# A change to a kernel

A Trainium2 kernel in raw Bass. Each change is traced through the code before it is run; then its result is given, and at the end why.

## The inputs

From the reference program:

~~~python
D_MODEL = 1024
BATCH = 1
SEQ = 256
DEPTH = 2
HEAD_DIM = 64
BRANCH_WIDTH = D_MODEL
N_BRANCH = 3
SSM_INNER = BRANCH_WIDTH
SSM_HEAD_DIM = 64
SSM_HEADS = SSM_INNER // SSM_HEAD_DIM
SSM_GROUPS = 4
SSM_HEADS_PER_GROUP = SSM_HEADS // SSM_GROUPS
SSM_STATE = 128
SSM_CONV_DIM = SSM_INNER + 2 * SSM_GROUPS * SSM_STATE
CONV_WIDTH = 4
SSD_CHUNK = 128
SWA_HEADS = BRANCH_WIDTH // HEAD_DIM
SWA_KV_HEADS = 4
SWA_GROUP = SWA_HEADS // SWA_KV_HEADS
SWA_WINDOW = 128
SWA_BLOCK = 128
FOX_HEADS = BRANCH_WIDTH // HEAD_DIM
FOX_BLOCK = 128
ROPE_THETA = 10000.0
NORM_EPS = 1e-6
IN_SIZES = (SSM_CONV_DIM, SSM_INNER, SSM_HEADS,
            SWA_HEADS * HEAD_DIM, SWA_KV_HEADS * HEAD_DIM, SWA_KV_HEADS * HEAD_DIM, BRANCH_WIDTH,
            FOX_HEADS * HEAD_DIM, FOX_HEADS * HEAD_DIM, FOX_HEADS * HEAD_DIM, FOX_HEADS, BRANCH_WIDTH,
            N_BRANCH * D_MODEL)
N_IN = sum(IN_SIZES)
DEPTH_2 = 1
MEM_LEN = 256
SSM_WIDTH = 512
SSM_GROUP = 16
SSM_STATE_2 = 64
def setup_inputs(seed=0):
    out = dict(first_inputs(seed))
    for name, value in second_inputs(seed + 1).items():
        if name != "x":
            out[name + "_2"] = value
    return out
def setup_inputs(seed=0):
    import zlib
    import numpy as np
    out = dict(_drawn_inputs(seed))
    spreads = {}
    factors = {'sinks': 3.731,
     'g_mem_2': 8.0,
     'lam_re_2': 64.0,
     'log_dt_2': 173.504,
     'c_im_2': 28.816,
     'g_q_2': 26.126,
     'g_k_2': 35.378,
     'g_qm_2': 6.594,
     'g_km_2': 7.961,
     'b_group_2': 52.976,
     'b_expert_2': 36.951,
     'lam_im_2': 8.0,
     'b_re_2': 8.0,
     'b_im_2': 8.0,
     'c_re_2': 8.0,
     'w_glu_2': 4.385,
     'g_ffn_2': 6.909}
    for name, (base, spread) in spreads.items():
        noise = np.random.default_rng([zlib.crc32(name.encode()), seed]).standard_normal(out[name].shape)
        drawn = base * np.exp(spread * noise) if base else spread * noise
        out[name] = __import__('jax').numpy.asarray(drawn.astype(out[name].dtype))
    for name, factor in factors.items():
        out[name] = (out[name] * factor).astype(out[name].dtype)
    return out
~~~

## The kernel

This version passes the check below. Parts that the changes do not touch are left out, as marked.

~~~python
from contextlib import ExitStack
from dataclasses import dataclass
import itertools
import numpy as np
import concourse.bass as bass
from concourse import mybir
F32 = mybir.dt.float32
F32R = mybir.dt.float32r
BF16 = mybir.dt.bfloat16
I32 = mybir.dt.int32
ALU = mybir.AluOpType
ACT = mybir.ActivationFunctionType
AX = mybir.AxisListType.X
ADD, SUB, MUL, MAX, MIN = ALU.add, ALU.subtract, ALU.mult, ALU.max, ALU.min
P = 128
D = 1024
S = 256
T = S // P
# ... lines 19 to 26 left out
PK = 2
CH = 512
# ... lines 29 to 43 left out
EXP, FF = 32, 512
NGRP, EPG = 4, 8
BLOCK_RANK = [0, 0, 1, 1, 2, 3, 4, 5, 6, 2] + list(range(7, EXP))
BLOCK_SKIP = [0, P, 0, P, 0, 0, 0, 0, 0, P] + [0] * (EXP - 7)
BLOCKS = len(BLOCK_RANK)
PAIRED = [min(S, 2 * S // (r + 1)) - skip <= P // 2 for r, skip in zip(BLOCK_RANK, BLOCK_SKIP)]
SLOTS = 2 * S
SLOT_QUARTERS = SLOTS // 256
LAST_START = [SLOTS - (P // 2 if paired else P) for paired in PAIRED]
UNITS_OF = 12
N_UNITS = UNITS_OF * BLOCKS
# ... lines 55 to 69 left out
    for _ in range(head):
# ... lines 71 to 77 left out
    for _ in main:
        pass
def run(steps):
    for _ in steps:
# ... lines 82 to 85 left out
        for _ in range(pieces):
            next(main)
    for _ in main:
        pass
def idle(n):
    for _ in range(n):
# ... lines 92 to 97 left out
    def __call__(self, sem, by=1):
        self.n[sem.name] = self.n.get(sem.name, 0) + by
        return self.n[sem.name]
class Own:
    def __init__(self, engine, sem):
        self.engine, self.sem, self.n = engine, sem, {}
        self.last = None
    def did(self, inst, sem=None, value=None):
        sem = self.sem if sem is None else sem
        if value is None:
            value = self.n.get(sem.name, 0) + 1
        self.n[sem.name] = value
        inst.then_inc(sem, 1)
        self.last = (sem, value)
    def prev(self):
        sem, value = self.last
        self.engine.wait_ge(sem, value)
class Banks:
    def __init__(self, slots):
        self.slots, self.at = slots, 0
    def turn(self):
        self.at += 1
        return self.slots[(self.at - 1) % len(self.slots)]
# ... lines 121 to 152 left out
def build(nc, d, out):
    ctx = ExitStack()
    with ctx:
        starts = {}
        def sb(name, cols, dt=F32):
            starts[name] = -(-nc.sbuf_base // 32) * 32
            return ctx.enter_context(nc.sbuf_tensor(name, [P, cols], dt))
        def over_tile(name, cols, tile, skip=0, dt=F32R):
            return nc.alloc_sbuf_tensor_at(name, [P, cols], dt, offset=starts[tile] + 4 * skip)
        def sem(name):
            return ctx.enter_context(nc.semaphore(name))
        own_act, own_dve, own_pool = sem("act"), sem("dve"), sem("pool")
        in_ident, in_consts, in_cols, in_rows, in_mem, in_pos = (sem("in_" + n) for n in ("ident", "consts", "cols", "rows", "mem", "pos"))
        in_x = [sem(f"in_x{i}") for i in range(2)]
        in_rows2, in_final, in_glu, in_router, stored = (sem(n) for n in ("in_rows2", "in_final", "in_glu", "in_router", "stored"))
# ... lines 168 to 173 left out
        full = [sem(f"full{i}") for i in range(8)]
        drained = [sem(f"drained{i}") for i in range(8)]
# ... lines 176 to 186 left out
        turns_made, turned_abs, table_made = sem("turns_made"), sem("turned_abs"), sem("table_made")
        quarter_scaled, quarter_used, x_final = sem("quarter_scaled"), sem("quarter_used"), sem("x_final")
        in_moe = [sem(f"in_moe{i}") for i in range(6)]
        m_hi, m_lo, m_used = sem("m_hi_made"), sem("m_lo_made"), sem("m_used")
# ... lines 191 to 196 stand in the diff
        small_cols = sb("small_cols", d["cols"].shape[1])
        x_t = sb("x", T * D)
        h_hi, h_lo = sb("h_hi", KD * S, F32R), sb("h_lo", KD * S, F32R)
        y_hi, y_lo = sb("y_hi", KD * S, F32R), sb("y_lo", KD * S, F32R)
        merged = sb("merged", T * D)
        R = [sb(f"r{i}", T * D) for i in range(11)]
# ... lines 203 to 208 left out
        scratch = [sb(f"scratch{i}", CH) for i in range(4)]
# ... lines 210 to 214 left out
        bank_all = ctx.enter_context(nc.psum_tensor("bank", [P, 8 * CH], F32))
        banks = [bank_all[:, i * CH:(i + 1) * CH] for i in range(8)]
        ident, upto, ones_gt = consts[:, 0:128], consts[:, 128:256], consts[:, 256:512]
# ... lines 218 to 225 left out
        x3, m3 = tok(x_t[:, :]), tok(merged[:, :])
# ... lines 227 to 266 left out
        top1, top2, hot1, hot2, tot, key_1, key_2 = stat(T), stat(T), stat(T * EPG), stat(T * EPG), stat(T), stat(T), stat(T)
# ... lines 268 to 433 left out
        ht = [tok(over_tile(f"ht_{n}", T * D, f"r{2 + i}")[:, :]) for i, n in enumerate(("hi", "lo"))]
        xs = tuple(by_k(over_tile(f"xs_{n}", KD * SLOTS, f"r{4 + 2 * j}")[:, :], KD) for j, n in enumerate(("hi", "lo")))
# ... lines 436 to 443 left out
        hid = [R[1][:, i * FF:(i + 1) * FF] for i in range(2)]
        def apart(ap, k):
            return ap.rearrange("p (c k) -> p k c", k=k)
        hid_t = [(over_tile(f"hid_hi{i}", FF, "r1", D + i * FF), over_tile(f"hid_lo{i}", FF, "r0", i * FF)) for i in range(2)]
# ... lines 448 to 453 stand in the diff
        y_out = [merged[:, i * D:(i + 1) * D] for i in range(2)]
        slots = over_tile("slots", T * SLOTS, "scratch0")[:, :].rearrange("p (t s) -> p t s", t=T)
        router = by_k(R[1][:, 0:KD * (NGRP + EXP)], KD)
        gain_row = R[1][:, D:2 * D]
# ... lines 458 to 466 left out
        position = bias_rows[1][:, 240:244]
        start_f, before, beyond = (bias_rows[1][:, 248 + 36 * i:248 + 36 * i + BLOCKS] for i in range(3))
        key_col, rank_col, count_col, offset_col = (bias_rows[1][0:EXP, 460 + i:461 + i] for i in range(4))
        expert_i = bias_rows[1][:, 464:464 + BLOCKS].bitcast(I32)
        offset_all, count_all = (bias_rows[0][:, c:c + BLOCKS] for c in (304, 172))
# ... lines 472 to 477 left out
        counting = consts[:, CH:2 * CH]
# ... lines 479 to 481 left out
        def halves(n):
            hi, lo = w_halves[n % 4]
            _, cols, k = pieces[n]
            return tuple(a[:, 0:k * cols].rearrange("p (k n) -> p k n", k=k) for a in (hi, lo))
        def raw_of(n):
            c = (n % 6) * PK * CH
            _, cols, k = pieces[n]
            return w_raw[:, c:c + k * cols].rearrange("p (k n) -> p k n", k=k)
        acc, used_at, last_pv = {}, {}, {}
# ... lines 491 to 500 left out
        def tensor_program(e):
# ... lines 502 to 505 left out
            def take(ring, key):
                b = ring.turn()
                uses[b] += 1
                if uses[b] > 1:
                    e.wait_ge(drained[b], uses[b] - 1)
                acc[key] = (b, uses[b])
                return b, banks[b]
            def await_drained(key):
                b, n = acc[key]
                e.wait_ge(drained[b], n)
            def transposes(key, blocks, width=4, first=0):
                for g, b0 in enumerate(range(0, len(blocks), width), first):
# ... lines 518 to 520 left out
                    done.then_inc(full[b], 1)
# ... lines 522 to 562 left out
            def dense(chunks):
                for c in chunks:
# ... lines 565 to 569 left out
                    if c.out == "turned":
# ... lines 571 to 574 left out
                        done.then_inc(full[b], 1)
# ... lines 576 to 578 left out
                    if c.whole:
                        mine = []
                        for i in range(T * c.n_k // PK):
# ... lines 582 to 592 left out
                            if k0 + PK == c.n_k:
                                done.then_inc(full[b], 1)
# ... lines 595 to 608 left out
                    for k0 in range(0, c.n_k, c.pk):
# ... lines 610 to 614 left out
                        ends = k0 + PK == c.n_k
                        for t, (b, bank) in enumerate(got):
# ... lines 617 to 620 left out
                            if ends:
                                done.then_inc(full[b], 1)
# ... lines 623 to 627 left out
            def attention(tag, units, heads, dv, keys_of, products, rest, v_of, p_buf, pT_buf):
                per_bank = min(CH // dv, heads)
                filled = {}
                for i in range(len(units) + 2):
                    if i < len(units):
# ... lines 633 to 635 left out
                        last = [products(h0 + j, t, got[j][1][:, 0:keys], not rest) for j in range(2)]
                        for added in rest:
                            last = [added(h0 + j, t, got[j][1][:, 0:keys]) for j in range(2)]
# ... lines 639 to 808 left out
            def sparse():
# ... lines 810 to 814 left out
                for t in range(T):
                    for par in range(2):
# ... lines 817 to 820 left out
                        done.then_inc(full[b], 1)
# ... lines 822 to 841 left out
            def ssm():
# ... lines 843 to 845 left out
                def inputs(u):
                    k, j2 = divmod(u, 2)
                    e.wait_ge(in_b[k % 2], 32 * (k // 2 + 1))
                    for w in range(2):
# ... lines 850 to 852 left out
                        done.then_inc(full[b], 1)
                def outputs(k):
# ... lines 855 to 861 left out
                    done.then_inc(full[b], 1)
# ... lines 863 to 875 left out
                for k in range(0, 4, 2):
# ... lines 877 to 880 left out
                    done.then_inc(full[b], 1)
# ... lines 882 to 886 left out
            def route_quarter(q):
# ... lines 888 to 894 left out
                if q == 3:
                    done.then_inc(full[b], 1)
# ... lines 897 to 907 left out
            def moe():
                gate_up, down, turned, chosen_banks, misc = Banks([0, 1]), Banks([2, 3]), Banks([4]), Banks([5, 6]), Banks([7])
# ... lines 910 to 921 left out
                e.matmul(bank[0:EXP, 3 * EXP:3 * EXP + 1], m1, ones_bf[:, 0:1], start=False, stop=True).then_inc(full[b], 1)
                e.wait_ge(order_in, 4)
                b, bank = take(turned, ("order",))
                e.matmul(bank[:, 0:EXP + 3 * BLOCKS], ones[0:EXP, :], order_cols, start=True, stop=True).then_inc(full[b], 1)
                def select(q, f, ring=chosen_banks):
# ... lines 927 to 932 left out
                    done.then_inc(full[b], 1)
                def turn_hidden(x):
                    await_drained(("up", x))
                    b, bank = take(turned, ("gate_t" if PAIRED[x] else "hid", x))
                    if PAIRED[x]:
                        await_drained(("gate", x))
                        for j, rows_of in enumerate((gate_rows[x % 2], up_rows[x % 2])):
                            if j:
                                done.then_inc(full[b], 1)
                                b, bank = take(chosen_banks, ("up_t", x))
                            for k in range(4):
                                done = e.transpose(bank[:, k * P:(k + 1) * P], rows_of[:, k * P:(k + 1) * P], ident)
                    else:
                        for k in range(4):
                            done = e.transpose(bank[:, k * P:(k + 1) * P], hid[x % 2][:, k * P:(k + 1) * P], ident)
                    done.then_inc(full[b], 1)
                e.wait_ge(slots_ready, 1)
                e.wait_ge(ht_hi_made, 2 * T)
                early = Banks([5, 6, 2, 3, 4, 0, 1])
                for n, f in enumerate(FIRST_FILLS):
                    if n == 2:
                        e.wait_ge(ht_lo_made, 2 * T)
                    select(0, f, early)
                for x in range(BLOCKS + 1):
                    for i in range(units_in(x)):
# ... lines 958 to 963 stand in the diff
                            for f in range(2 * i, 2 * i + 2):
                                await_drained(("xs", 0, f))
                        if 0 < x < BLOCKS and i == 0:
                            e.wait_ge(window_hi, x)
                            e.wait_ge(window_lo, x)
                        if i == units_in(x) - 4 and x:
                            await_drained(("up_t" if PAIRED[x - 1] else "hid", x - 1))
                            got = [take(down, ("down", x - 1, n)) for n in range(2)]
                        if whole_unit(u):
# ... lines 973 to 975 left out
                            for n, (b, bank) in enumerate(got):
                                done = e.matmul(bank[0:P // 2, :], hid_whole[(x - 1) % 2][:, k * P // 2:(k + 1) * P // 2],
                                                raw[:, n * CH:(n + 1) * CH], start=k == 0, stop=k == 3)
                        else:
                            e.wait_ge(m_lo, halved_before[u] + 1)
                            hi, lo = unit_halves(halved_before[u])
                            if x < BLOCKS and i < 8:
                                for j in range(2):
                                    k, cols = 2 * (i % 4) + j, slice(j * FF, (j + 1) * FF)
                                    if PAIRED[x]:
                                        both_halves = windows[x % 2][0][:, k, :]
                                        e.matmul(bank_up[:, :], both_halves, hi[:, cols], start=k == 0, stop=False)
                                        done = e.matmul(bank_up[:, :], both_halves, lo[:, cols], start=False, stop=k == KD - 1)
                                    else:
                                        done = product(bank_up[:, :], tuple(a[:, k, :] for a in stationary(x)), (hi[:, cols], lo[:, cols]), k == 0, k == KD - 1)
                            else:
                                k = i % 4
                                for n, (b, bank) in enumerate(got):
# ... lines 994 to 1000 left out
                                                   (hi[:, n * CH:(n + 1) * CH], lo[:, n * CH:(n + 1) * CH]), k == 0, k == 3)
                        done.then_inc(m_used, 1)
                        if i in fill_steps(x):
                            f = 2 * x + fill_steps(x).index(i)
# ... lines 1005 to 1010 stand in the diff
                e.wait_ge(masks_made, 1)
                weave(dense(L[l]["mamba"]), mamba(l), n_pieces(L[l]["mamba"]), MAMBA)
                weave(dense(L[l]["window"]), window(l), n_pieces(L[l]["window"]), WINDOW)
                weave(dense(L[l]["forget"]), forget(l), n_pieces(L[l]["forget"]), FORGET)
                if l < LAYERS - 1:
                    weave(dense(L[l]["last"]), next_norm(l + 1), n_pieces(L[l]["last"]), NEXT)
                else:
                    weave(dense(L[l]["last"]), prepare(), n_pieces(L[l]["last"]), PREPARE)
# ... lines 1019 to 1025 left out
            weave(dense(e2["last"]), bridge(), n_pieces(e2["last"]), BRIDGE)
            moe()
        @block.vector
        def vector_program(v):
# ... lines 1030 to 1032 left out
            def await_full(key):
                b, n = acc[key]
                v.wait_ge(full[b], n)
                return b, n, banks[b]
            def await_drained(key):
                b, n = acc[key]
                v.wait_ge(drained[b], n)
            def tt(out_, a, b, op, sem=None, value=None):
                o.did(v.tensor_tensor(out_, a, b, op), sem, value)
            def ts(out_, a, s1, s2, op0, op1=None, sem=None, value=None):
                o.did(v.tensor_scalar(out_, a, s1, s2, op0) if op1 is None else v.tensor_scalar(out_, a, s1, s2, op0, op1), sem, value)
            def stt(out_, a, s1, b, op0, op1, sem=None, value=None):
                o.did(v.scalar_tensor_tensor(out_, a, s1, b, op0, op1), sem, value)
# ... lines 1046 to 1069 left out
            def split_half(s, half):
                for j in range(T):
# ... lines 1072 to 1075 left out
                    tt(by_k(scratch[2 + j][:, :], 4), by_k(bank[:, :], 4), bc(small_cols[:, s.col0 + 4 * half:s.col0 + 4 * half + 4], P), MUL, drained[b], n)
# ... lines 1077 to 1092 left out
            def do_split(s):
# ... lines 1094 to 1100 left out
                if s.col0 is None:
                    for g, (hi, lo), k in groups:
                        b, n, bank = await_full(("split", s.tag, g))
                        v.wait_ge(half_made, nx(half_made))
                        tt(lo, by_k(bank[:, 0:w * P], w), hi.bitcast(F32), SUB, drained[b], n)
                    return
                for g in range(len(groups) + 1):
                    if g < len(groups):
# ... lines 1109 to 1112 left out
                        tt(by_k(scratch[2 + g % 2][:, 0:w * P], w), by_k(bank[:, 0:w * P], w), bc(small_cols[:, s.col0 + k:s.col0 + k + w], P), MUL, drained[b], n)
# ... lines 1114 to 1117 left out
            def evict(c, tiles):
                for t in tiles if c.out != "turned" else ():
                    if c.out == "silu":
# ... lines 1121 to 1124 left out
                        stt(c.dst(t), e_t[:, 0:c.n], 1.0, bank[:, 0:c.n], ADD, MUL, drained[b], n)
                    elif c.out == "branch" and c.whole:
# ... lines 1127 to 1129 left out
                        if c.first:
                            stt(c.dst(t), g, 1.0, bank[:, :], ADD, MUL, drained[b], n)
                        else:
                            stt(g, g, 1.0, bank[:, :], ADD, MUL, drained[b], n)
                            o.prev()
                            tt(c.dst(t), c.dst(t), g, ADD, merged_ready)
                    elif c.out == "branch":
                        await_drained(((c.name[0], "gate", c.name[2]), t))
                        b, n, bank = await_full((c.name, t))
                        if c.first:
                            stt(c.dst(t), scratch[2 + t][:, :], 1.0, bank[:, :], ADD, MUL, drained[b], n)
                        else:
                            stt(scratch[2 + t][:, :], scratch[2 + t][:, :], 1.0, bank[:, :], ADD, MUL, drained[b], n)
                            o.prev()
                            tt(c.dst(t), c.dst(t), scratch[2 + t][:, :], ADD, merged_ready)
                    elif c.out == "residual":
# ... lines 1146 to 1148 left out
                        else:
                            stt(c.dst(t), bank[:, :], 0.5, c.dst(t), MUL, ADD, drained[b], n)
# ... lines 1151 to 1459 left out
            def table(half):
# ... lines 1461 to 1470 left out
                for i in range(2):
                    cols = slice(i * D, (i + 1) * D)
# ... lines 1473 to 1574 left out
            def ssm():
# ... lines 1576 to 1613 left out
                def skip(k):
                    b, n, bank = await_full(("ys", k))
                    dcol = small_cols[:, COLS2["d_skip"] + k:COLS2["d_skip"] + k + 1]
                    stt(ysT[:, k, :], uT[:, k, :], dcol, bank[:, 0:S], MUL, ADD, drained[b], n)
# ... lines 1618 to 1659 left out
            def gain_quarter(q):
                half, t = QUARTERS[q]
                await_drained((("out2", half), t))
                cols = slice(half * CH, (half + 1) * CH)
# ... lines 1664 to 1677 left out
            def route():
# ... lines 1679 to 1686 left out
                for t in range(T):
                    stt(lg3[:, t, :], lv[:, t, 0:NGRP], r[:, t:t + 1], b_grp, MUL, ADD)
                    stt(le3[:, t, :], lv[:, t, NGRP:NGRP + EXP], r[:, t:t + 1], b_exp, MUL, ADD, *((drained[b], n) if t == T - 1 else ()))
# ... lines 1690 to 1730 left out
                ts(order_cols[:, 0:EXP], ident[0:EXP, 0:EXP], offset_col, None, MUL, sem=order_in)
# ... lines 1732 to 1737 left out
                tt(tok(place), tok(bank[:, 0:T * EXP]), offset.unsqueeze(1).to_broadcast([P, T, EXP]), ADD, drained[b], n)
                tt(count_all, by_rank[:, EXP + BLOCKS:EXP + 2 * BLOCKS], block_skip, SUB)
                tt(offset_all, by_rank[:, EXP + 2 * BLOCKS:EXP + 3 * BLOCKS], block_skip, ADD, drained[bo], no)
# ... lines 1741 to 1747 left out
            def slots_of(q):
                cols = slice(q * 256, (q + 1) * 256)
                for t in range(T):
                    ts(slots[:, t, cols], counting[:, cols], position[:, t:t + 1], None, ALU.is_equal)
                o.prev()
                for t in range(T):
                    stt(slots[:, t, cols], counting[:, cols], position[:, T + t:T + t + 1], slots[:, t, cols].bitcast(F32), ALU.is_equal, ADD,
                        slots_ready if t == T - 1 else None)
            def starts():
                tt(start_f, offset_all, block_last, MIN)
                o.prev()
                o.did(v.tensor_copy(start_i, start_f), starts_ready)
                tt(before, offset_all, start_f, SUB)
# ... lines 1761 to 1763 left out
                ts(before, before, lane, SKIP, ALU.is_gt, MUL)
                ts(beyond, beyond, lane, SKIP, ALU.is_le, MUL)
                o.prev()
                stt(before, start_f, lane, before, ADD, ADD)
# ... lines 1768 to 1773 stand in the diff
                v.wait_ge(ht_hi_made, q + 1)
                stt(dst[1], src, row_r[:, t:t + 1], dst[0].bitcast(F32), MUL, SUB, ht_lo_made)
            def weights():
                tt(tok(lg), tok(lg), bc(g_gate, NGRP), SUB, soft_in)
                tt(top2, top2, top1, SUB, soft_in)
# ... lines 1779 to 1781 left out
                ts(tot, top2, 1.0, None, ADD)
# ... lines 1783 to 1785 left out
                o.did(v.reciprocal(top1, tot))
                o.prev()
                tt(top2, top2, top1, MUL)
# ... lines 1789 to 1794 left out
            def move_window(x):
# ... lines 1796 to 1800 left out
                if x >= 2:
                    v.wait_ge(m_used, first_unit(x - 2) + 8)
                v.tensor_copy(window_parts(x)[1], xs[1][:, :, bass.DynSlice(start, SLOTS - LAST_START[x])]).then_inc(window_lo, 1)
            def moe():
# ... lines 1805 to 1822 left out
                for x in range(BLOCKS + 1):
                    for i in range(units_in(x)):
                        u = first_unit(x) + i
                        y = x if i == 8 else 0 if (x, i) == (1, 0) else None
                        if y is not None and y < BLOCKS:
# ... lines 1828 to 1830 left out
                            v.wait_ge(m_used, first_unit(y) + 8)
                            if PAIRED[y]:
                                o.did(v.tensor_copy(by_k(up_rows[y % 2], 4), apart(banks[bu][:, :], 4)), drained[bu], nu)
                            else:
                                tt(by_k(hid[y % 2], 4), apart(banks[bu][:, :], 4), by_k(hid[y % 2], 4), MUL, drained[bu], nu)
                        if x and i == (3 if x < BLOCKS else 0):
# ... lines 1837 to 1851 left out
                            else:
                                tt(lo[:, :], bank[:, :], hi[:, :].bitcast(F32), SUB, drained[b], n)
                        for n in halves_due(u):
                            low_half(n)
                        if halves_of and (i == 5 or x == BLOCKS):
                            at, whole, part = halves_of.pop()
                            v.wait_ge(hid_product, sum(PAIRED[:at]))
                            tt(part[1], whole[:, P:2 * P], part[0].bitcast(F32), SUB, hid_halves)
                        if late and late[0][0] <= u:
                            fill(*late.pop(0)[1])
                        if i in fill_steps(x):
                            f = 2 * x + fill_steps(x).index(i)
                            if f % 2:
                                late.append((u + 1, (1, f)))
                        if i == (8 if x else 4) and x + 1 < BLOCKS:
# ... lines 1867 to 1882 stand in the diff
                    split_half(L[l]["h"], 0)
                yield
                split_half(L[l]["h"], 1)
                row_factor()
                yield
                if l == 0:
# ... lines 1889 to 1893 left out
                    o.did(v.tensor_copy(idbf[:, :], ident), masks_made)
                    v.wait_ge(gates_hi, 1)
                    tt(gates_half[1], gates_raw, gates_half[0].bitcast(F32), SUB, gates_lo)
# ... lines 1897 to 1926 left out
        def scalar_program(a):
# ... lines 1928 to 1931 left out
            def await_full(key):
                b, n = acc[key]
                a.wait_ge(full[b], n)
                return b, banks[b]
            def await_drained(key):
                b, n = acc[key]
                a.wait_ge(drained[b], n)
            def feed(upto):
                while n_fed[0] <= min(upto, n_halved - 1):
# ... lines 1941 to 1945 left out
                    a.copy(halves(n)[0], raw_of(n)).then_inc(w_hi, 1)
# ... lines 1947 to 1961 left out
            def split_half(s, half):
                for j in range(T):
                    await_drained(("split", s.tag, 2 * half + j))
                    a.copy(s.pair[0][:, 4 * half:4 * half + 4, j * P:(j + 1) * P], by_k(scratch[2 + j][:, :], 4)).then_inc(half_made, 1)
            def do_split(s):
                w = width_of(s)
                if s.whole:
                    for g, (dst,), k in groups_of(s) if s.col0 is None else ():
                        b, bank = await_full(("split", s.tag, g))
                        if s.scale is None:
                            a.copy(dst, by_k(bank[:, 0:w * P], w)).then_inc(drained[b], 1)
# ... lines 1973 to 1975 left out
                for g, (hi, lo), k in groups_of(s):
                    if s.col0 is None:
                        b, bank = await_full(("split", s.tag, g))
                        a.copy(hi, by_k(bank[:, 0:w * P], w)).then_inc(half_made, 1)
                    else:
                        await_drained(("split", s.tag, g))
                        a.copy(hi, by_k(scratch[2 + g % 2][:, 0:w * P], w)).then_inc(half_made, 1)
            def evict(c, tiles):
                if c.out == "turned":
# ... lines 1985 to 1987 left out
                    a.copy(c.dst, bank[0:c.n, 0:S]).then_inc(drained[b], 1)
                    return
                for t in tiles:
                    if c.out == "plain":
                        b, bank = await_full((c.name, t))
                        if c.whole:
                            a.copy(c.dst(t), bank[:, 0:c.n]).then_inc(drained[b], 1)
# ... lines 1995 to 1997 left out
                    elif c.out == "silu":
# ... lines 1999 to 2001 left out
                        a.activation(scratch[len(silus) % 2][:, 0:c.n], bank[:, 0:c.n], ACT.Tanh, scale=row_h[:, t:t + 1]).then_inc(tanh_made, 1)
# ... lines 2003 to 2006 left out
                    elif c.out == "gate":
# ... lines 2008 to 2012 left out
                        a.activation(scratch[2 + t][:, :], bank[:, :], ACT.Tanh, scale=row_h[:, t:t + 1]).then_inc(drained[b], 1)
# ... lines 2014 to 2036 left out
            def copy_out(key, dst):
                b, bank = await_full(key)
                a.copy(dst, bank).then_inc(drained[b], 1)
            def copy_blocks(key, yT_, n_k):
                w = min(4, n_k)
                for g in range(T * n_k // w):
                    t, k = divmod(g * w, n_k)
                    b, bank = await_full(key + (g,))
                    a.copy(yT_[:, k:k + w, t * P:(t + 1) * P], by_k(bank[:, 0:w * P], w)).then_inc(drained[b], 1)
# ... lines 2046 to 2120 left out
            def window(l):
                b, bank = await_full(("inv", l, 0))
                a.copy(inverse, bank[0:3, 0:S]).then_inc(drained[b], 1)
# ... lines 2124 to 2196 left out
            def fill(q, f):
                b, bank = await_full(("xs", q, f))
                a.copy(xs[0][:, f:f + 2, q * 256:(q + 1) * 256], by_k(bank[:, :], 2)).then_inc(drained[b], 1)
            def move_window(x):
# ... lines 2201 to 2205 left out
                if x >= 2:
                    a.wait_ge(m_used, first_unit(x - 2) + 8)
                a.copy(window_parts(x)[0], xs[0][:, :, bass.DynSlice(start, SLOTS - LAST_START[x])]).then_inc(window_hi, 1)
            def high_half(n):
                u = halved_units[n]
                a.wait_ge(in_moe[load_of(u)[0]], 16 * (load_of(u)[1] + 1))
                if n >= RING:
                    a.wait_ge(m_used, halved_units[n - RING] + 1)
                elif n == 0:
                    await_full(("router",))
                a.copy(unit_halves(n)[0], unit_raw(u)).then_inc(m_hi, 1)
            def copy_quarter(q):
                half, t = QUARTERS[q]
                b, bank = await_full(("split", "ffn", q))
                a.copy(h_all[:, 4 * half:4 * half + 4, t * P:(t + 1) * P], by_k(bank[:, :], 4)).then_inc(drained[b], 1)
# ... lines 2221 to 2239 left out
            def moe():
# ... lines 2241 to 2251 left out
                for x in range(BLOCKS + 1):
                    for i in range(units_in(x)):
                        u = first_unit(x) + i
                        if i == 0 and x >= 2:
                            a.wait_ge(m_used, u)
                            if x >= 4:
                                a.wait_ge(scattered[x % 2], 16 * (x // 2 - 1))
                            for n in range(2):
                                b, _ = acc[("down", x - 2, n)]
                                rows_of = P // 2 if PAIRED[x - 2] else P
                                a.copy(y_out[x % 2][0:rows_of, n * CH:(n + 1) * CH], banks[b][0:rows_of, :]).then_inc(drained[b], 1)
                        if x and i == (3 if x < BLOCKS else 0):
# ... lines 2264 to 2266 left out
                            else:
                                b, bank = await_full(("hid", x - 1))
                                a.copy(hid_t[(x - 1) % 2][0][:, :], bank[:, :]).then_inc(hid_hi_made, 1)
                        for n in halves_due(u):
                            high_half(n)
                        if x and PAIRED[x - 1] and i == (4 if x < BLOCKS else 0):
                            a.wait_ge(hid_done, sum(PAIRED[:x]))
                            a.copy(hid_part[(x - 1) % 2][0], hid_whole[(x - 1) % 2][:, P:2 * P]).then_inc(hid_product, 1)
# ... lines 2275 to 2282 left out
                        if x < BLOCKS and i == 5:
                            b, n = acc[("gate", x)]
                            a.wait_ge(m_used, first_unit(x) + 4)
                            if PAIRED[x]:
                                a.copy(by_k(gate_rows[x % 2], 4), apart(banks[b][:, :], 4)).then_inc(drained[b], 1)
                            else:
                                a.activation(by_k(hid[x % 2], 4), apart(banks[b][:, :], 4), ACT.Silu).then_inc(drained[b], 1)
# ... lines 2290 to 2299 stand in the diff
                    a.wait_ge(in_x[0], 16 * T)
                yield
                split_half(L[l]["h"], 1)
                if l == 0:
                    squares(x3, normed, 0)
# ... lines 2305 to 2308 left out
                squares(x3, normed, 1).then_inc(squares_summed, 1)
                a.wait_ge(factor_made, l + 1)
                yield
                if l == 0:
                    a.wait_ge(in_gates, 16 * LAYERS)
                    a.copy(gates_half[0], gates_raw).then_inc(gates_hi, 1)
# ... lines 2315 to 2344 left out
        def pool_program(g):
# ... lines 2346 to 2367 left out
            def scale_quarter(k):
# ... lines 2369 to 2378 left out
                g.tensor_tensor(c0, c0, tmc[1], SUB)
# ... lines 2380 to 2383 left out
            def braided():
                g.wait_ge(bias_used, sum(c.bias is not None for e in L for c in e["forget"] + e["last"]))
                for k in range(4):
                    scale_quarter(k)
            def store_rows(x):
                if x == 0:
                    g.wait_ge(rows_ready, 1)
                for key in (("down", x, 0), ("down", x, 1)):
                    b, n = acc[key]
                    g.wait_ge(drained[b], n)
                n = P // 2 if PAIRED[x] else P
                g.indirect_dma_start(d["y_rows"][:, :], bass.IndirectOffsetOnAxis(ap=row_i[0:n, x:x + 1], axis=0), y_out[x % 2][0:n, :], None,
# ... lines 2396 to 2409 stand in the diff
            o.prev()
            norm_root()
            store_gates()
            for l in range(LAYERS):
                per = len([c for c in L[l]["forget"] + L[l]["last"] if c.bias is not None])
# ... lines 2415 to 2419 left out
            for _ in range(3):
# ... lines 2421 to 2424 left out
        def sync_program(s):
# ... lines 2426 to 2441 left out
            def load_rows(l):
# ... lines 2443 to 2446 left out
                s.dma_start(rows[:, 0:80], d["rows"][:, r0:r0 + 80].to_broadcast([P, 80])).then_inc(in_rows, 16)
            def prepare():
# ... lines 2449 to 2454 left out
                s.dma_start(pos_i[:, T:T + S], d["pos"].to_broadcast([P, S])).then_inc(in_pos, 16)
# ... lines 2456 to 2464 left out
            def ssm():
                yield
                for u in range(8):
                    if u in (1, 3):
                        for w in range(2):
                            b, n = acc[("bu", u // 2, 1, w)]
                            s.wait_ge(full[b], n)
                        load_b(u // 2 + 2)
                    if u in (3, 5):
                        b, n = acc[("ys", (u - 3) // 2)]
                        s.wait_ge(full[b], n)
# ... lines 2476 to 2482 left out
            def load_x(half):
                for t in range(T):
                    s.dma_start(x3[:, t, half * CH:(half + 1) * CH], d["x"][t * P:(t + 1) * P, half * CH:(half + 1) * CH]).then_inc(in_x[half], 16)
            load_x(0)
            s.dma_start(ident, d["consts"][:, 0:P]).then_inc(in_ident, 16)
            feed(0)
            s.dma_start(small_cols[:, :], d["cols"]).then_inc(in_cols, 16)
# ... lines 2490 to 2504 left out
            s.dma_start(rows2[:, :], d["rows"][:, r0:r0 + n_small].to_broadcast([P, n_small])).then_inc(in_rows2, 16)
            b, n = acc[("memT", 3)]
            s.wait_ge(full[b], n)
            s.dma_start(R[9][:, 0:D], d["rows"][:, ROWS2["final"]:ROWS2["final"] + D].to_broadcast([P, D])).then_inc(in_final, 16)
# ... lines 2509 to 2515 left out
            def load_half(expert, x, kind, j):
                slot = 2 * ("w_gate", "w_up", "w_down").index(kind) + j
                if x:
                    u = first_unit(x - 1) + 2 * slot if slot < 4 else first_unit(x) + 8 + 2 * j
                    s.wait_ge(*((m_used, u + 2) if whole_unit(u) else (m_lo, halved_before[u + 2])))
# ... lines 2521 to 2525 left out
            def bridge():
# ... lines 2527 to 2531 left out
                s.dma_start(gain_row, d["rows"][:, ROWS2["ffn"]:ROWS2["ffn"] + D].to_broadcast([P, D])).then_inc(in_gain, 16)
                s.wait_ge(y_ssm_done, 1)
                s.dma_start(counting, d["consts"][:, 1280:1280 + CH]).then_inc(in_counting, 16)
                s.dma_start(bias_rows[0][:, 0:3 * BLOCKS], d["consts"][:, 1280 + CH:1280 + CH + 3 * BLOCKS]).then_inc(in_blocks, 16)
                b, n = acc[("split", ("mem", 2), 1)]
                s.wait_ge(full[b], n)
                yield from idle(len(BRIDGE))
            weave(dense(e2["last"]), bridge(), n_pieces(e2["last"]), BRIDGE)
# ... lines 2540 to 2544 left out
            for x in range(BLOCKS + 2):
                if x < BLOCKS:
                    experts.append(s.value_load(expert_i[0:1, x:x + 1], min_val=0, max_val=EXP - 1))
                    load_half(experts[x], x, "w_gate", 0)
                    load_half(experts[x], x, "w_gate", 1)
                for j in range(2):
                    load_down(x - 2, j, True)
                    if x < BLOCKS:
# ... lines 2553 to 2562 stand in the diff
    c[:, 0:128] = np.eye(P)
    c[:, 128:256] = i[:, None] <= i[None, :]
    c[:, 256:384] = 1.0
    c[:, 384:512] = i[:, None] > i[None, :]
    c[:, 512:640] = np.where(i[:, None] >= i[None, :], 0.0, NEG)
# ... lines 2568 to 2586 left out
def kernel(**inputs):
# ... lines 2588 to 2592 left out
    cols, at = [], []
# ... lines 2594 to 2646 left out
    d["y_rows"] = nc.dram_tensor("y_rows", (2 * S, D), F32, kind="Internal").ap()
# ... lines 2648 to 2651 left out
~~~

## The check

Each version is built for the chip and then run in the instruction-level simulator with its race detector on. The run must end, and the outputs must be finite and agree with the reference within bounds. A version can fail by a data race, a semaphore race, a deadlock, NaN or inf, wrong values, a read of memory that it has not written, or a refusal by the build. The simulator fills memory that was never written with NaN and refuses most reads of bytes that still belong to an earlier tile.

## Change 1, to the kernel above

~~~diff
--- before.py
+++ after.py
@@ -191,6 +191,7 @@
         in_gain, ht_hi_made, ht_lo_made, mask_ready, slots_ready = (sem(n) for n in ("in_gain", "ht_hi_made", "ht_lo_made", "mask_ready", "slots_ready"))
         router_ready, gained_made, token_factor, in_counting = (sem(n) for n in ("router_ready", "gained_made", "token_factor", "in_counting"))
         order_in, order_ready, in_blocks, hid_hi_made, hid_product, hid_halves, hid_done = (sem(n) for n in ("order_in", "order_ready", "in_blocks", "hid_hi_made", "hid_product", "hid_halves", "hid_done"))
+        last_in, rows_cleared = sem("last_in"), sem("rows_cleared")
         starts_ready, rows_ready, own_rows_ready, window_hi, window_lo = (sem(n) for n in ("starts_ready", "rows_ready", "own_rows_ready", "window_hi_made", "window_lo_made"))
         scattered, in_y = ([sem(f"{n}{i}") for i in range(2)] for n in ("scattered", "in_y"))
         consts = sb("consts", 1280)
@@ -448,6 +449,12 @@
         gate_rows, up_rows = hid, [over_tile(f"up_rows{i}", FF, "r1", D + i * FF, F32)[:, :] for i in range(2)]
         gate_t, hid_whole = ([over_tile(f"{n}{i}", FF // 2, "r0", i * FF + j * FF // 2, F32)[:, :] for i in range(2)] for j, n in enumerate(("gate_t", "hid_whole")))
         gate_silu_t = [h[:, 0:FF // 2] for h in hid]
+        last_blocks = (BLOCKS - 2, BLOCKS - 1)
+        last_by_token = scratch[1][:, 0:2 * P].rearrange("p (w t s) -> p w t s", w=2, t=T)
+        of_last = scratch[1][:, 2 * P:3 * P].rearrange("p (t s) -> p t s", t=T)
+        last_mask = scratch[1][:, 3 * P:4 * P].rearrange("p (w s) -> p w s", w=2)
+        last_weights = scratch[0][0:P // 2, :].rearrange("p (w t s) -> p w t s", w=2, t=T)
+        own_rows = [[R[3][:, 0:D], R[3][:, D:2 * D]], [R[2][:, D:2 * D], R[0][:, D:2 * D]]]
         def two_sums(bank):
             return bank.rearrange("p (k h s) -> p k s h", k=4, h=2)
         hid_part = [tuple(over_tile(f"hid_part_{n}{i}", P, "r1", D + i * FF + j * P)[:, :] for j, n in enumerate(("hi", "lo"))) for i in range(2)]
@@ -958,6 +965,22 @@
                         u = first_unit(x) + i
                         if x and i == (2 if x < BLOCKS else 0):
                             turn_hidden(x - 1)
+                        if (x, i) == (3, 0):
+                            e.wait_ge(last_in, 1)
+                            b, bank = take(misc, ("last",))
+                            for w in range(2):
+                                for t in range(T):
+                                    c = (2 * w + t) * P
+                                    done_last = e.transpose(bank[0:P // 2, c:c + P], last_by_token[:, w, t, :], ident)
+                            done_last.then_inc(full[b], 1)
+                        if x == BLOCKS and i == 0:
+                            await_drained(("last",))
+                            ends = Banks([0, 1, 7, 5])
+                            for n in range(2):
+                                await_drained(("down", last_blocks[0], n))
+                                for t in range(T):
+                                    _, bank_end = take(ends, ("end", t, n))
+                                    e.matmul(bank_end[:, :], last_weights[:, 0, t, :], y_out[last_blocks[0] % 2][0:P // 2, n * CH:(n + 1) * CH], start=True, stop=False)
                         if x < BLOCKS and i in (0, 4):
                             b_up, bank_up = take(gate_up, (("gate", "up")[i // 4], x))
                         if x == 0 and i < 4:
@@ -1005,6 +1028,12 @@
                             if f == 0:
                                 e.wait_ge(slots_ready, 2)
                             select(1, f)
+                for n in range(2):
+                    await_drained(("down", last_blocks[1], n))
+                    for t in range(T):
+                        b = acc[("end", t, n)][0]
+                        e.matmul(banks[b][:, :], last_weights[:, 1, t, :], y_out[last_blocks[1] % 2][0:P // 2, n * CH:(n + 1) * CH],
+                                 start=False, stop=True).then_inc(full[b], 1)
             for l in range(LAYERS):
                 weave(dense(L[l]["first"]), first(l), n_pieces(L[l]["first"]), FIRST, 0)
                 e.wait_ge(in_consts, 16)
@@ -1768,6 +1797,19 @@
                 o.prev()
                 tt(row_i, before, beyond, ADD, rows_ready)
                 ts(position_i, position, -1.0, None, ADD, sem=own_rows_ready)
+            def last_rows():
+                places = counting[:, LAST_START[-1]:SLOTS]
+                for w, x in enumerate(last_blocks):
+                    ts(last_mask[:, w, :], places, offset_all[:, x:x + 1], None, ALU.is_gt)
+                o.prev()
+                tt(last_mask[:, 0, :], last_mask[:, 0, :], last_mask[:, 1, :], SUB)
+                for t in range(T):
+                    ts(of_last[:, t, :], places, position[:, t:t + 1], top1[:, t:t + 1], ALU.is_equal, MUL)
+                    ts(last_by_token[:, 1, t, :], places, position[:, T + t:T + t + 1], top2[:, t:t + 1], ALU.is_equal, MUL)
+                o.prev()
+                tt(of_last, of_last, last_by_token[:, 1, :, :], ADD)
+                o.prev()
+                tt(last_by_token, of_last.unsqueeze(1).to_broadcast([P, 2, T, P // 2]), last_mask.unsqueeze(2).to_broadcast([P, 2, T, P // 2]), MUL, last_in)
             def low_quarter(q):
                 half, t = QUARTERS[q]
                 dst, src = quarter_of(q)
@@ -1867,16 +1909,23 @@
                             move_window(x + 1)
                         if (x, i) == (1, 5):
                             next(weighing)
-                b, n = acc[("down", BLOCKS - 1, 1)]
-                v.wait_ge(m_used, N_UNITS)
-                v.wait_ge(scattered[(BLOCKS - 1) % 2], 16 * ((BLOCKS - 1) // 2))
-                o.did(v.tensor_copy(y_out[(BLOCKS - 1) % 2][0:P // 2, CH:D], banks[b][0:P // 2, :]), drained[b], n)
+                        if (x, i) == (2, 5):
+                            o.prev()
+                            last_rows()
+                        if (x, i) == (3, 5):
+                            b, n, bank = await_full(("last",))
+                            o.did(v.tensor_copy(last_weights.rearrange("p w t s -> p (w t s)"), bank[0:P // 2, :]), drained[b], n)
                 for t in range(T):
                     v.wait_ge(in_y[t], 32)
-                    yt = R[2 + t][:, :].rearrange("p (c d) -> p c d", c=2)
-                    stt(x3[:, t, :], yt[:, 0, :], top1[:, t:t + 1], x3[:, t, :], MUL, ADD)
-                    o.prev()
-                    stt(x3[:, t, :], yt[:, 1, :], top2[:, t:t + 1], x3[:, t, :], MUL, ADD, x_final)
+                    stt(x3[:, t, :], own_rows[t][0], top1[:, t:t + 1], x3[:, t, :], MUL, ADD)
+                    o.prev()
+                    stt(x3[:, t, :], own_rows[t][1], top2[:, t:t + 1], x3[:, t, :], MUL, ADD)
+                o.prev()
+                for n in range(2):
+                    for t in range(T):
+                        b, _, bank = await_full(("end", t, n))
+                        cols = slice(n * CH, (n + 1) * CH)
+                        tt(x3[:, t, cols], x3[:, t, cols], bank[:, :], ADD, x_final)
             def first(l):
                 if l == 0:
                     v.wait_ge(in_cols, 16)
@@ -2290,10 +2339,11 @@
                         if (x, i) == (1, 3):
                             softmax(lg)
                             softmax(top2)
-                b, n = acc[("down", BLOCKS - 1, 0)]
                 a.wait_ge(m_used, N_UNITS)
                 a.wait_ge(scattered[(BLOCKS - 1) % 2], 16 * ((BLOCKS - 1) // 2))
-                a.copy(y_out[(BLOCKS - 1) % 2][0:P // 2, 0:CH], banks[b][0:P // 2, :]).then_inc(drained[b], 1)
+                for n in range(2):
+                    b, _ = acc[("down", BLOCKS - 1, n)]
+                    a.copy(y_out[(BLOCKS - 1) % 2][0:P // 2, n * CH:(n + 1) * CH], banks[b][0:P // 2, :]).then_inc(drained[b], 1)
             def first(l):
                 if l == 0:
                     split_half(L[l]["h"], 0)
@@ -2396,14 +2446,20 @@
                                      bounds_check=2 * S - 1, oob_is_err=False).then_inc(scattered[x % 2], 16)
             def moe():
                 norm_root()
-                for x in range(BLOCKS):
+                for x in range(last_blocks[0]):
                     store_rows(x)
+                    if x == 0:
+                        g.wait_ge(scattered[0], 16)
+                        o.did(g.memset(own_rows[0][0][0:P // 2, :], 0.0))
+                        o.prev()
+                        g.dma_start(d["y_rows"][LAST_START[-1]:SLOTS, :], own_rows[0][0][0:P // 2, :]).then_inc(rows_cleared, 16)
+                        g.wait_ge(rows_cleared, 16)
                 g.wait_ge(own_rows_ready, 1)
                 for i in range(2):
-                    g.wait_ge(scattered[i], 16 * ((BLOCKS + 1 - i) // 2))
+                    g.wait_ge(scattered[i], 16 * ((last_blocks[0] + 1 - i) // 2))
                 for t in range(T):
                     for c in range(2):
-                        g.indirect_dma_start(R[2 + t][:, c * D:(c + 1) * D], None, d["y_rows"][:, :],
+                        g.indirect_dma_start(own_rows[t][c], None, d["y_rows"][:, :],
                                              bass.IndirectOffsetOnAxis(ap=position_i[:, c * T + t:c * T + t + 1], axis=0),
                                              bounds_check=SLOTS - 1, oob_is_err=False).then_inc(in_y[t], 16)
             o.did(g.memset(minus_half, -0.5))
@@ -2553,10 +2609,11 @@
                         load_half(experts[x], x, "w_up", j)
                 for j in range(2):
                     load_down(x - 1, j, False)
-            for t in range(T):
-                s.wait_ge(x_final, t + 1)
-                s.dma_start(out[t * P:(t + 1) * P, :], x3[:, t, :]).then_inc(stored, 16)
-            s.wait_ge(stored, 16 * T)
+            for n in range(2):
+                for t in range(T):
+                    s.wait_ge(x_final, n * T + t + 1)
+                    s.dma_start(out[t * P:(t + 1) * P, n * CH:(n + 1) * CH], x3[:, t, n * CH:(n + 1) * CH]).then_inc(stored, 16)
+            s.wait_ge(stored, 32 * T)
 def shape_constants():
     i = np.arange(P)
     c = np.zeros((P, 1280 + CH + 3 * BLOCKS), np.float32)
~~~

### Trace

1. Hunks in order.
 - Semaphores `last_in` and `rows_cleared` are added.
 - Views are added: `last_by_token`, `of_last` and `last_mask` in `scratch[1]`, `last_weights` in `scratch[0]`, and `own_rows` in R[3], R[2] and R[0].
 - TensorE: at (3,0) four transposes go into bank 7 under key `("last",)`. At x == BLOCKS, four `("end", t, n)` groups open in banks 0, 1, 7, 5. After the loop they are closed with `then_inc(full[b], 1)`.
 - VectorE: `last_rows` runs at (2,5) and a copy of bank 7 at (3,5). The tail adds gathered rows, then the four end banks, with `x_final` incremented four times.
 - ScalarE: both halves of the last block's `y_out` are copied here.
 - GpSimd: scatters stop at block 32, rows 448..511 of `y_rows` are cleared, and the gathers go to `own_rows`.
 - SP: four half-row stores instead of two.

2. Numbers. BLOCKS is 10 + 25 = 35, so `last_blocks` is (33, 34), ranks 30 and 31. Each has at most 16 rows (512 // 31 and 512 // 32), so both are PAIRED and `LAST_START` is 448. N_UNITS = 420. With `i == units_in(x) - 4` starting the down units, 8 units for x = 0, 12 for x = 1..34 and 4 for x = 35 add to 420. So `first_unit(2)` is 20 and `first_unit(35)` is 416.

3. Are the masks right? Offsets of ranks 30 and 31 are at least 480, so `tt(start_f, offset_all, block_last, MIN)` gives 448 for both. `position_i` is position minus 1, so positions are one-based and `slots_of` compares them with `counting`. `counting[:, 448:512]` then names places 449..512, row s of either window being place 449+s. `is_gt` on the two offsets and the subtraction leave rank 30 in mask 0 and rank 31 in mask 1. The selection is sound.

4. Does `scratch[1]` still hold `slots`? `slots` spans scratch0 and scratch1 and is read by `select`. The window of block 2, moved at (1,8), can start at 256 and needs the quarter-1 fills, so those selects come before it. `last_rows` at (2,5) is later on the same queue. `last_weights` in scratch0 is written at (3,5) after `await_full(("last",))`. `fill_steps` is left out, but nothing printed contradicts this order.

5. Transposes: `e.wait_ge(last_in, 1)` follows the final `tt` of `last_rows`. The inputs are [128, 64] and the outputs [64, 128] at columns 0, 128, 256, 384 of bank 7, one bank in all. One `full` increment matches one take. VectorE reaches (2,5) before TensorE needs (3,0), since its waits there concern earlier units. No cycle appears.

6. Clear of `y_rows`: `store_rows(0)` waits the drains of down 0, which ScalarE makes after `a.wait_ge(m_used, u)` with u = 20. `g.wait_ge(scattered[0], 16)`, the memset, `o.prev()`, the DMA and `g.wait_ge(rows_cleared, 16)` are in sequence, and block 1's scatter follows. R[3] held `ht` low, whose selects precede by the argument of step 4. Whether other left-out views lie in R[2], R[3] or the upper half of R[0] is not printed.

7. Scatter counts: `16 * ((33 + 1 - i) // 2)` is 272 for i = 0 (blocks 0, 2, ..., 32: 17) and 256 for i = 1 (blocks 1, ..., 31: 16). ScalarE at x = 35 waits `scattered[1]` for 16 * 16 = 256, and at the tail `scattered[0]` for 16 * 17 = 272. Both totals are reached without blocks 33 and 34.

8. TensorE at (35, 0): `await_drained(("down", 33, n))` needs ScalarE's copy at (35, 0), which needs `m_used` 416. Unit 415 gave it already. `take(ends, ...)` yields bank 0 for (t0, n0), bank 1 for (t1, n0), bank 7 for (t0, n1) and bank 5 for (t1, n1). The takes wait only `drained`: gate 34 and up 34 were awaited in `turn_hidden(34)`, `("last",)` just above, and a use of bank 5 by `up_t` is drained by work that does not need these groups. The groups sit in separate banks, so each `start=True` leaves the others alone. Per the Trainium skill's PSUM page, the clear covers one bank.

9. Close of the groups: each final matmul increments `full[b]` once, and VectorE runs `await_full(("end", t, n))`, which is `v.wait_ge(full[b], n)` with n equal to `uses[b]` at the take. Does `full[0]` reach that number? `take` does `uses[b] += 1` for every key, and `acc[key] = (b, uses[b])`.

10. Banks 0 and 1 are also the `gate_up` ring: `b_up, bank_up = take(gate_up, (("gate", "up")[i // 4], x))` at i = 0 and i = 4 of each x < BLOCKS. That is two takes per block, 70 over 35 blocks, 35 on each bank. What increments do those uses make? The gate/up branch is printed whole: the products, then `done.then_inc(m_used, 1)`. No `full` increment is there. The consumers confirm it: ScalarE at i == 5 uses `b, n = acc[("gate", x)]` with `a.wait_ge(m_used, first_unit(x) + 4)`, and VectorE uses `v.wait_ge(m_used, first_unit(y) + 8)`. Neither waits `full`.

11. Trip by trip, let U be the takes of bank 0 before block 0, each with its one `full` increment. Block 0's gate makes uses U+1, block 17's U+18, block 34's U+35, while `full[0]` stays at U. The end take makes it U+36, so VectorE waits `full[0]` ≥ U+36. The closing matmul for (t0, n0) raises `full[0]` to U+1. No later instruction increments it. Bank 1 falls short the same way. The old code never waited `full` of these banks after the gates began, so the gap had no effect there.

12. Could a hidden line supply the 35? The left-out lines inside the unit loop lie in the down branches, whose banks are 2 and 3, or before a down matmul. `take` and VectorE's `await_full` are printed in full. A surplus of 35 from earlier phases would have made their waits on `full[0]` pass before the data was there, which the pattern of one increment per use does not suggest.

13. Banks 7 and 5: `("last",)`, `select` and `turn_hidden` all increment `full`, so those two waits are reachable. They come third and fourth, or after the stuck one: the loop order is n = 0, t = 0 first, which is bank 0.

14. Consequence: VectorE stops at its first end wait. `x_final` never reaches 1, as its only increments follow that wait, and SP stays at `s.wait_ge(x_final, 1)`. No output is stored.

15. Weighing: the masks, clear, scatter counts and drains hold on the printed lines. The overlays of R[0], R[2] and R[3] rest on unseen lines. The certain fault on every schedule is the `full[0]` wait, counted with gate uses that only raise `m_used`. The forecast is that the run never ends, with VectorE waiting for bank 0.

Verdict before the run: it deadlocks (chance of passing: 5 in 100).

### Result

The version deadlocked.

~~~text
DeadlockException: Deadlock detected!
simulate(): machine quiescent with 9 timeline(s) still parked — deadlock:
  Core 0: DVE is stuck at I-14615 (TensorTensor, kernel.py:1070): full0 (Sem136) is 55 and must be >= 90. Everything found on this core that adds to it has run; PE I-9749 (Matmult, kernel.py:1035) is the last in program order.
  Core 0: ACT is stuck at I-20800 (EventSemaphore, just after kernel.py:2346): barrier_Pool_Activation_PE_DVE_SP_release (Sem97) is 0 and must be >= 1. PL I-20809 (EventSemaphore) would add 4, but comes 1 instruction after I-20808, where PL is stuck.
  Core 0: SP is stuck at I-20786 (DMACopy, kernel.py:2615): x_final (Sem209) is 0 and must be >= 1. DVE I-14615 (TensorTensor, kernel.py:1070) would add 1, but DVE is stuck at it; 3 more instructions would add to it.
  Core 0: PL is stuck at I-20808 (EventSemaphore, just after kernel.py:2462): barrier_Pool_Activation_PE_DVE_SP_gather (Sem96) is 2 and must be >= 4. SP I-20805 (Drain, just after kernel.py:2615) would add 1, but comes 5 instructions after I-20786, where SP is stuck; 1 more instruction would add to it.
  Core 0: PE is stuck at I-20802 (EventSemaphore, just after kernel.py:1035): barrier_Pool_Activation_PE_DVE_SP_release (Sem97) is 0 and must be >= 1. PL I-208
~~~

## Trying a fix

Steps 9 to 11 found it: DVE needs `full0` at 90, the take count, but it stops at 55 because 35 gate uses raise only `m_used`. Bank 1 matches. A repair can count closings on a complete counter, `m_used`. The message is cut in its PE entry.

~~~diff
--- before.py
+++ after.py
@@ -1034,5 +1034,5 @@
                         b = acc[("end", t, n)][0]
                         e.matmul(banks[b][:, :], last_weights[:, 1, t, :], y_out[last_blocks[1] % 2][0:P // 2, n * CH:(n + 1) * CH],
-                                 start=False, stop=True).then_inc(full[b], 1)
+                                 start=False, stop=True).then_inc(m_used, 1)
             for l in range(LAYERS):
                 weave(dense(L[l]["first"]), first(l), n_pieces(L[l]["first"]), FIRST, 0)
@@ -1924,5 +1924,6 @@
                 for n in range(2):
                     for t in range(T):
-                        b, _, bank = await_full(("end", t, n))
+                        v.wait_ge(m_used, N_UNITS + n * T + t + 1)
+                        bank = banks[acc[("end", t, n)][0]]
                         cols = slice(n * CH, (n + 1) * CH)
                         tt(x3[:, t, cols], x3[:, t, cols], bank[:, :], ADD, x_final)
~~~

The four closings raise `m_used` from 420 to 424 in the order in which VectorE waits for 421 to 424. ScalarE's wait for `N_UNITS` precedes the copies that release the closings, so the extra increments are ordered after it. No semaphore or space is added. The remaining risk is a race or a wrong value in the final rows, above all in the `own_rows` views over R[0], R[2] and R[3], whose other users are partly left out. Chance of passing: 85 in 100.

The patched version passed the check.

The run confirms that the four closings on `m_used`, waited for at 421 to 424, let the run end with values in bounds and no race reported; the patched version was not run on a chip. The patch cures the fault and gives up no overlap or part of the change. The bank 1 wait was not tested alone. No other printed wait on `full` needs mending.

## Why change 1 failed

A wait for at least a count needs increments that add up to it. `take` does `uses[b] += 1` for every key, but a target built from it holds for `full` only while each use of the bank also raises `full`. Before the change the gate and up consumers waited `m_used`, so no printed wait asked `full` of these banks after the gates began. A chip would hang too: the debugging page of the Trainium skill lists unsatisfiable semaphore waits as a cause of hangs.

The trace in hindsight. The forecast was right. Steps 9 to 11 decided it.

Step 3's "counting[:, 448:512] then names places 449..512" is an inference: the contents of `counting` are not printed, but one-based positions that `slots_of` compares with `counting` imply it. The patched version, which keeps those lines, agrees with it in the simulator.

Step 12's left-out lines were open too; the message settles them for bank 0, since `full0` falls short by all 35. Step 6's unseen overlays of R[0], R[2] and R[3] and step 4's `fill_steps` were also open. The patched version leaves those views and that schedule unchanged and passes, which settles them for the simulator only. Step 11's claim about bank 1 was not run, as VectorE stopped at bank 0, and the patched version no longer waits on its `full`.

To carry over. When a change adds a wait on a shared per-bank counter whose target comes from counting takes, check that every earlier take of that bank also raised that counter; here the gate and up products signalled `m_used` instead.
